# A change to a kernel

A Trainium2 kernel in raw Bass. Each change is traced through the code before it is run; then its result is given, and at the end why.

## The inputs

From the reference program:

~~~python
D_MODEL = 1024
BATCH = 1
SEQ = 512
DEPTH = 2
GRID_W = 64
CTX_LEN = 256
MLA_HEADS = 8
MLA_NOPE = 64
MLA_ROPE = 32
MLA_QK = MLA_NOPE + MLA_ROPE
MLA_V = 64
MLA_Q_RANK = 768
MLA_KV_RANK = 256
MLA_WIDTH = MLA_HEADS * MLA_V
MLA_SCALE = 1.0 / math.sqrt(MLA_QK)
NA_HEADS = 4
NA_HEAD_DIM = 64
NA_WIDTH = NA_HEADS * NA_HEAD_DIM
NA_WIN_R = 8
NA_WIN_C = 16
NA_SCALE = 1.0 / math.sqrt(NA_HEAD_DIM)
POOL_WINDOWS = (2, 4, 8, 16)
POOL_GROUPS = 4
POOL_GROUP_DIM = 64
POOL_WIDTH = POOL_GROUPS * POOL_GROUP_DIM
MIX_WIDTH = MLA_WIDTH + NA_WIDTH + POOL_WIDTH
IN_COLS = MLA_Q_RANK + MLA_KV_RANK + MLA_ROPE + 3 * NA_WIDTH + POOL_WIDTH
D_FF = 2816
N_MOD = 9
ROPE_BASE = 10000.0
Q_BLOCK = 128
EPS = 1e-6
kernel_name = "hybrid_mla_natten_pool_macaron_dit"
_drawn_inputs = setup_inputs
def setup_inputs(seed: int = 0) -> dict:
    key = jax.random.key(seed)
    ks = jax.random.split(key, 24)
    f32 = jnp.float32
    L = DEPTH
    def nrm(k, shape, s):
        return jax.random.normal(k, shape, f32) * s
    return {
        "x": nrm(ks[0], (BATCH, SEQ, D_MODEL), 1.0),
        "c": nrm(ks[1], (BATCH, D_MODEL), 1.0),
        "ctx": nrm(ks[2], (BATCH, CTX_LEN, D_MODEL), 1.0),
        "c_ctx": nrm(ks[3], (D_MODEL,), 1.0),
        "w_mod": nrm(ks[4], (L, D_MODEL, N_MOD * D_MODEL), 0.5 * D_MODEL ** -0.5),
        "b_mod": nrm(ks[5], (L, N_MOD * D_MODEL), 0.02),
        "w_ffn_gate": nrm(ks[6], (L, 2, D_MODEL, D_FF), D_MODEL ** -0.5),
        "w_ffn_up": nrm(ks[7], (L, 2, D_MODEL, D_FF), D_MODEL ** -0.5),
        "w_ffn_down": nrm(ks[8], (L, 2, D_FF, D_MODEL), D_FF ** -0.5),
        "w_in": nrm(ks[9], (L, D_MODEL, IN_COLS), D_MODEL ** -0.5),
        "g_cq": 1.0 + nrm(ks[10], (L, MLA_Q_RANK), 0.05),
        "w_q_up": nrm(ks[11], (L, MLA_Q_RANK, MLA_HEADS * MLA_QK), MLA_Q_RANK ** -0.5),
        "g_ckv": 1.0 + nrm(ks[12], (L, MLA_KV_RANK), 0.05),
        "w_kv_up": nrm(ks[13], (L, MLA_KV_RANK, MLA_HEADS * (MLA_NOPE + MLA_V)), MLA_KV_RANK ** -0.5),
        "g_mla_q": 1.0 + nrm(ks[14], (L, MLA_QK), 0.05),
        "g_mla_k": 1.0 + nrm(ks[15], (L, MLA_QK), 0.05),
        "g_na_q": 1.0 + nrm(ks[16], (L, NA_HEAD_DIM), 0.05),
        "g_na_k": 1.0 + nrm(ks[17], (L, NA_HEAD_DIM), 0.05),
        "na_rpb": nrm(ks[18], (L, NA_HEADS, 2 * NA_WIN_R - 1, 2 * NA_WIN_C - 1), 0.1),
        "w_pool": nrm(ks[19], (L, POOL_GROUPS, POOL_GROUP_DIM, POOL_GROUP_DIM), POOL_GROUP_DIM ** -0.5),
        "pool_scale": 1.0 + nrm(ks[20], (L, POOL_WIDTH), 0.05),
        "w_out": nrm(ks[21], (L, MIX_WIDTH, D_MODEL), MIX_WIDTH ** -0.5),
    }
def setup_inputs(seed=0):
    import zlib
    import numpy as np
    out = dict(_drawn_inputs(seed))
    spreads = {}
    factors = {'ctx': 3.042,
     'g_cq': 8.0,
     'g_ckv': 8.0,
     'g_mla_q': 8.0,
     'g_mla_k': 8.0,
     'g_na_q': 8.0,
     'g_na_k': 8.0,
     'na_rpb': 25.055,
     'pool_scale': 5.949}
    for name, (base, spread) in spreads.items():
        noise = np.random.default_rng([zlib.crc32(name.encode()), seed]).standard_normal(out[name].shape)
        drawn = base * np.exp(spread * noise) if base else spread * noise
        out[name] = __import__('jax').numpy.asarray(drawn.astype(out[name].dtype))
    for name, factor in factors.items():
        out[name] = (out[name] * factor).astype(out[name].dtype)
    return out
~~~

## The kernel

This version passes the check below. Parts that the changes do not touch are left out, as marked.

~~~python
from contextlib import ExitStack
import numpy as np
import concourse.bass as bass
from concourse import mybir
F32 = mybir.dt.float32
F32R = mybir.dt.float32r
ALU = mybir.AluOpType
ACT = mybir.ActivationFunctionType
AX_X = mybir.AxisListType.X
P = 128
D_MODEL = 1024
KD = D_MODEL // P
SEQ, CTX = 512, 256
TOK = SEQ + CTX
PARTS = ((0, SEQ), (SEQ, TOK))
DEPTH = 2
GRID_W = 64
MLA_HEADS, NOPE, ROPE, V_DIM = 8, 64, 32, 64
QK = NOPE + ROPE
Q_RANK, KV_RANK = 768, 256
MLA_SCALE = QK ** -0.5
NA_HEADS, NA_DIM, WIN_R, WIN_C = 4, 64, 8, 16
NA_WIDTH = NA_HEADS * NA_DIM
NA_SCALE = NA_DIM ** -0.5
POOL_G = 4
D_FF = 2816
HALF = D_FF // P // 2
N_MOD = 9
MOD_TILES = N_MOD * KD
EPS = 1e-6
NEG = -1.0e30
C_Q, C_KV, C_KR = 0, Q_RANK, Q_RANK + KV_RANK
C_QN = C_KR + ROPE
C_KN, C_VN, C_POOL = C_QN + NA_WIDTH, C_QN + 2 * NA_WIDTH, C_QN + 3 * NA_WIDTH
RPB_R, RPB_C = 2 * WIN_R - 1, 2 * WIN_C - 1
BIAS_SLOTS = RPB_R - 1
STATS = 6
V_BMOD, V_GCQ, V_GCKV, V_PSC, V_GQ, V_GK, V_GNQ, V_GNK, V_C = 0, 72, 78, 80, 82, 83, 84, 85, 86
PAD = 8
POOLW = PAD + CTX + PAD + SEQ + PAD
MIX_ORDER = [("pool", 0), ("cq", 0), ("cq", 1), ("cq", 2), ("wpool", 0), ("pool", 1), ("cq", 3), ("cq", 4), ("cq", 5),
             ("wpool", 1), ("ckv", 0), ("ckv", 1)]
MIX_COL = {"pool": C_POOL, "cq": C_Q, "ckv": C_KV}
# ... lines 44 to 51 left out
MIX_FEATURES = _n
def q_tiles(l):
    return (TOK if l < DEPTH - 1 else SEQ) // P
def units_of(l):
    tiles = TOK // P
    return [("qn", 0, t) for t in range(q_tiles(l))] + [("kn", 0, t) for t in range(tiles)] + \
        [("vn", 0, t) for t in range(tiles)] + [("q", g, t) for g in range(2) for t in range(q_tiles(l))] + \
        [("kv", 0, t) for t in range(tiles)]
UNITS = [units_of(l) for l in range(DEPTH)]
KQ, KKV = Q_RANK // P, KV_RANK // P
HALF_Q = MLA_HEADS // 2 * QK
KV_COLS = MLA_HEADS * (NOPE + V_DIM)
VN_PITCH = NA_WIDTH + ROPE
WREG = 2 * 2304
PIECES = [("qn", KD, 2560, NA_WIDTH, c * P, P) for c in range(2)] + [("kn", KD, 0, NA_WIDTH, c * P, P) for c in range(2)] + \
# ... lines 67 to 69 left out
T_P = len(MIX_ORDER)
T_WO = T_P + len(PIECES)
PIECE_OF = {"qn": (0, 2, 2560, NA_WIDTH, NA_WIDTH, KD), "kn": (2, 4, 0, NA_WIDTH, NA_WIDTH, KD),
            "vn": (4, 7, 2304, VN_PITCH, VN_PITCH, KD), "q0": (7, 9, 0, HALF_Q, HALF_Q, KQ),
            "q1": (9, 11, 2304, HALF_Q, HALF_Q, KQ), "kv": (11, 13, 0, KV_COLS, KV_COLS, KKV)}
SPLIT_AT = {("qn", 0, 0): 2, ("qn", 0, 1): 3, ("kn", 0, 0): 4, ("kn", 0, 1): 5, ("kn", 0, 2): 6, ("vn", 0, 0): 7,
            ("vn", 0, 1): 8, ("q", 0, 0): 9, ("q", 0, 1): 10, ("q", 1, 0): 11, ("q", 1, 1): 12}
REGION_AFTER = {2: ("ckv", 1), 4: "qn", 7: "kn", 9: "vn", 11: "q0"}
FF_TILES = 2 * (2 * HALF + KD)
WIDTHS = []
FF_T0, FF_O0, MIX_T0, MIX_O0 = [], [], [], []
N_START = SEQ // P + CTX // P + 2
# ... lines 82 to 94 left out
N_TILES, O_END = len(WIDTHS), _o
class Nth:
    def __init__(self, i, stride, const):
        if isinstance(i, int):
            i, stride, const = 0, 0, i * stride + const
        self.i, self.stride, self.const = i, stride, const
    def __add__(self, k):
        return Nth(self.i, self.stride, self.const + k)
    def _at(self, stride, const):
        return self.i * stride + const if stride else const
    def n(self, plus=0):
        return self._at(self.stride, self.const + plus)
    def half(self, plus=0, times=1):
        assert self.stride % 2 == 0
        return self._at(self.stride // 2 * times, (self.const // 2 + plus) * times)
    @property
    def odd(self):
        assert self.stride % 2 == 0
        return self.const % 2
def steps(eng, a, b):
    if b - a == 1:
        yield a
    else:
        with eng.Fori(a, b) as i:
            yield i
def width(t0, stride, a, b):
    w = {WIDTHS[t0 + stride * i] if t0 + stride * i < N_TILES else 0 for i in range(a, b)}
    assert len(w) == 1
    return w.pop()
START_MOD = 2 * KD
MOD_GROUP = 4
FF_SEGS = [
# ... lines 127 to 131 left out
def last_pair(inst, half):
    return max((v0 + b - 1 for _, b, _, v0 in FF_SEGS[inst][half] if v0 is not None), default=None)
FF_EXTRA = [[19, 31], [None] * 2, [None] * 2, [None] * 2]
def program(nc, x, c, ctx_in, c_ctx, w_mod, b_mod, w_gate, w_up, w_down, w_in, g_cq, w_q_up, g_ckv, w_kv_up,
            g_mla_q, g_mla_k, g_na_q, g_na_k, na_rpb, w_pool, pool_scale, w_out,
            k_ident, k_cos, k_sin, k_invcnt, out, na_bias):
    with ExitStack() as ctx:
        def sem(name):
            return ctx.enter_context(nc.semaphore(name))
        base = (nc.sbuf_base + 63) // 64 * 64
        place = {}
        def sb(name, shape, dt, at=None, off=0):
            nonlocal base
            size = int(np.prod(shape[1:])) * 4
            if at is None:
                start, base = base, base + (size + 31) // 32 * 32
            else:
                start = place[at][0] + off
                assert off + size <= place[at][1] + 0, (name, off, size, place[at])
            place[name] = (start, size)
            return nc.alloc_sbuf_tensor_at(name, shape, dt, offset=start)
# ... lines 153 to 176 left out
        na_st = sb("na_st", [P, 3, NA_WIDTH], F32, "scratch", TOK * 4)
        sqk = sb("sqk", [P, 2, MLA_HEADS * NOPE], F32, "scratch", 0)
        sg = sb("sg", [P, TOK], F32, "scratch", 0)
        sf = sb("sf", [P, TOK], F32, "scratch", 2 * TOK * 4)
        q_f = sb("q_f", [P, MLA_HEADS, TOK], F32, "harea", 0)
        k_f = sb("k_f", [P, MLA_HEADS, TOK], F32, "harea", KD * TOK * 4)
        q_st = sb("q_st", [P, 3, HALF_Q], F32, "harea", KD * TOK * 4)
        turned = sb("turned", [P, 2, MLA_HEADS // 2 * ROPE], F32, "harea", (KD * TOK + 3 * HALF_Q) * 4)
        k_st = sb("k_st", [P, 3, MLA_HEADS * QK], F32, "wring", hi_at + 2304 * 4)
        RQ, RK = Q_RANK // P, KV_RANK // P
        cq_hi = sb("cq_hi", [P, RQ, TOK], F32R, "sarea", 0)
# ... lines 188 to 193 left out
        vn_f = sb("vn_f", [P, TOK // P, NA_WIDTH], F32, "sarea", na_at + 4 * TOK * 4)
        v_both = sb("v_both", [P, TOK // P, MLA_HEADS, 2 * V_DIM], F32R, "sarea", 0)
        y_f = sb("y_f", [P, 6, TOK], F32, "harea", KD * TOK * 4)
        vn_both = [sb(f"vn_both{i}", [P, TOK // P, 2, 2 * NA_DIM], F32R, at, off * TOK * 4)
# ... lines 198 to 225 left out
        kr_tmp = sb("kr_tmp", [P, SEQ // P, ROPE], F32, "mod_acc", 2 * (TOK // P) * ROPE * 4)
        u_stat = sb("u_stat", [P, 2, 4, MLA_HEADS], F32)
        c_stat = sb("c_stat", [P, 7, 8], F32)
        stat = sb("stat", [P, STATS, 3], F32)
# ... lines 230 to 240 left out
        pair = [ctx.enter_context(nc.psum_tensor(f"pair{i}", [P, 1024], F32)) for i in range(2)]
        pmid = ctx.enter_context(nc.psum_tensor("pmid", [P, 1024], F32))
        psum2 = ctx.enter_context(nc.psum_tensor("psum2", [P, 1024], F32))
        mod_row_ps = [x[0:2, a:a + MOD_GROUP * P] for x in (pmid, psum2) for a in (0, 512)]
        x_loaded, const_loaded = sem("x_loaded"), sem("const_loaded")
        vec_zero, vec_loaded = sem("vec_zero"), sem("vec_loaded")
        gain_scaled = sem("gain_scaled")
        const_set, cs_ready, vec_half_ready = sem("const_set"), sem("cs_ready"), sem("vec_half_ready")
        w_loaded = [sem("w_loaded0"), sem("w_loaded1")]
        w_hi_done, w_lo_done = sem("w_hi_done"), sem("w_lo_done")
        acc_done = sem("acc_done")
        acc_free = [sem("acc_free0"), sem("acc_free1")]
        mod_loaded, mod_step, mod_summed, mod_pair_read = (
            sem(f"mod_{k}") for k in ("loaded", "step", "summed", "pair_read"))
        mod_first_loaded = [sem(f"mod_first_loaded{i}") for i in range(START_MOD // MOD_GROUP)]
        mod_done, mod_row_act, mod_row_dve = sem("mod_done"), sem("mod_row_act"), sem("mod_row_dve")
        mod_turned, mod_started = sem("mod_turned"), sem("mod_started")
        mv_ready = sem("mv_ready")
        gate_ready = sem("gate_ready")
        n_sq, n_acc, n_sum, n_std, n_rstd = (sem(f"n_{k}") for k in ("sq", "acc", "sum", "std", "rstd"))
        n_bc, n_t, n_hi, n_lo = (sem(f"n_{k}") for k in ("bc", "t", "hi", "lo"))
        s_hi_done = sem("s_hi_done")
        bias_neg, bias_filled, bias_stored = sem("bias_neg"), sem("bias_filled"), sem("bias_stored")
        table_loaded, turn_ready = sem("table_loaded"), sem("turn_ready")
        inv_loaded = sem("inv_loaded")
        pads_set, pool_step, pool_hi_done, pool_lo_done = (
            sem(n) for n in ("pads_set", "pool_step", "pool_hi_done", "pool_lo_done"))
        c_sq, c_added, c_hi, c_sum, c_read, c_root = (sem(f"c_{k}") for k in ("sq", "added", "hi", "sum", "read", "root"))
        u_sq, u_sum, u_std, u_rec, u_t = (sem(f"u_{k}") for k in ("sq", "sum", "std", "rec", "t"))
        k_summed, k_refined = sem("k_summed"), sem("k_refined")
        kr_out, kr_sq, kr_sum, kr_turn = (sem(f"kr_{k}") for k in ("out", "sq", "sum", "turn"))
        q_part, q_turned, k_staged = sem("q_part"), sem("q_turned"), sem("k_staged")
        ev_dve, ev_act = sem("ev_dve"), sem("ev_act")
        w_loaded_pool = sem("w_loaded_pool")
        a_hi, a_lo, v_hi_done = sem("a_hi"), sem("a_lo"), sem("v_hi_done")
        a_s, a_max, a_exp, a_rsum, a_copied, a_t, a_pth, a_ptl, a_pv, a_out = (
            sem(f"a_{k}") for k in ("s", "max", "exp", "rsum", "copied", "t", "pth", "ptl", "pv", "out"))
        a_added = sem("a_added")
        bias_hi_done, bias_lo_done, ident_ready = sem("bias_hi_done"), sem("bias_lo_done"), sem("ident_ready")
        a_latent_t, a_latent_hi, a_latent_lo = (sem(f"a_latent_{k}") for k in ("t", "hi", "lo"))
        tt_loaded = [sem("tt_loaded0"), sem("tt_loaded1")]
        y_hi_done, y_lo_done, y_last_done = sem("y_hi_done"), sem("y_lo_done"), sem("y_last_done")
        s_lo_done = sem("s_lo_done")
        out_staged, out_stored = sem("out_staged"), [sem("out_stored0"), sem("out_stored1")]
        def load(eng, t, src, dst):
            if not (t.stride == 0 and t.const < 2):
                eng.wait_ge(w_lo_done, t.n(-1))
            eng.dma_start(dst, src).then_inc(w_loaded[t.odd], 16)
        def split_hi(eng, t, w, done, raw=w_raw):
            if w == 0:
                return
            if done is not None:
                eng.wait_ge(acc_done, done.n(1))
            eng.wait_ge(w_loaded[t.odd], t.half(1, 16))
            eng.activation(w_hi[:, t.odd, 0:w], raw[:, t.odd, 0:w], ACT.Copy).then_inc(w_hi_done, 1)
        def split_lo(eng, t, w, raw=w_raw):
            if w == 0:
                return
            eng.wait_ge(w_hi_done, t.n(1))
            eng.tensor_tensor(w_lo[:, t.odd, 0:w], raw[:, t.odd, 0:w], w_hi[:, t.odd, 0:w].bitcast(F32),
                              ALU.subtract).then_inc(w_lo_done, 1)
        def read_out(o):
            return o.half(1)
        def product(eng, t, o, chunks, lhs, rhs, cols):
            products(eng, [(t, o, lhs)], chunks, rhs, cols)
        def products(eng, outs, chunks, rhs, cols, before_chunk=None):
            for t, o, _ in outs:
                if t is not None:
                    eng.wait_ge(w_lo_done, t.n(1))
                eng.wait_ge(acc_free[o.odd], o.half())
            for k in range(chunks):
                if before_chunk:
                    before_chunk(k)
                first, end = k == 0, k == chunks - 1
                for _, o, lhs in outs:
                    wh, wl = lhs(k)
                    for a, b in cols:
                        (rh, rl), dst = rhs(k, a, b), pair[o.odd][0:wh.shape[-1], a:b]
                        eng.matmul(dst, wh, rh, start=first, stop=False)
                        eng.matmul(dst, wh, rl, start=False, stop=False)
                    for a, b in cols:
                        (rh, rl), dst = rhs(k, a, b), pair[o.odd][0:wh.shape[-1], a:b]
                        last = eng.matmul(dst, wl, rh, start=False, stop=end)
                    if end:
                        last.then_inc(acc_done, 1)
        def wtile(t, per=P):
            return lambda k: (w_hi[:, t.odd, k * per:(k + 1) * per], w_lo[:, t.odd, k * per:(k + 1) * per])
        def h_moving(k, a, b):
            return h_hi[:, k, a:b], h_lo[:, k, a:b]
        def q_cols(l):
            return PARTS if l < DEPTH - 1 else PARTS[:1]
        def q_width(l):
            return q_cols(l)[-1][1]
        def mix_cols(l, kind):
            return q_cols(l) if kind in ("pool", "wpool", "cq") else PARTS
        norms = []
        def norm_bases(q):
            return sum(n["chunks"] for n in norms[:q]), sum(n["chunks"] + 1 for n in norms[:q])
        def norm_square(eng, q, k):
            n, (_, a0) = norms[q], norm_bases(q)
            w = n["w"]
            if n["after"]:
                eng.wait_ge(n_lo, n["after"])
            if not (a0 == 0 and k.const == 0):
                eng.wait_ge(n_acc, k.n(a0))
            eng.activation(sq[:, k.odd, 0:w], n["src"](k.n()), ACT.Square).then_inc(n_sq, 1)
        def norm_clear(eng, q):
            if q:
                eng.wait_ge(n_sum, q)
            eng.memset(acc[:, 0:norms[q]["w"]], 0.0).then_inc(n_acc, 1)
        def norm_add(eng, q, k):
            w, (b0, a0) = norms[q]["w"], norm_bases(q)
            eng.wait_ge(n_sq, k.n(norms[q]["squares"] + 1))
            eng.wait_ge(n_acc, k.n(a0 + 1))
            eng.tensor_tensor(acc[:, 0:w], acc[:, 0:w], sq[:, k.odd, 0:w], ALU.add).then_inc(n_acc, 1)
        def norm_sum(eng, q):
            n, (_, a0) = norms[q], norm_bases(q)
            eng.wait_ge(n_acc, a0 + n["chunks"] + 1)
            for tc in range(n["w"] // P):
                last = eng.matmul(n["psum"][:, tc:tc + 1], acc[:, tc * P:(tc + 1) * P], ones[:, 0:1], start=True, stop=True)
            last.then_inc(n_sum, 1)
        def norm_std(eng, q):
            n = norms[q]
            m = n["w"] // P
            eng.wait_ge(n_sum, q + 1)
            if q:
                eng.wait_ge(n_rstd, q)
            eng.activation(nstat[:, 0, 0:m], n["psum"][:, 0:m], ACT.Sqrt, bias=eps[:, 0:1],
                           scale=1.0 / (n["chunks"] * P)).then_inc(n_std, 1)
        def norm_rstd(eng, q):
            m = norms[q]["w"] // P
            eng.wait_ge(n_std, q + 1)
            if q:
                eng.wait_ge(n_bc, q)
            eng.reciprocal(nstat[:, 1, 0:m], nstat[:, 0, 0:m]).then_inc(n_rstd, 1)
        def norm_spread(eng, q):
            n = norms[q]
            eng.wait_ge(n_rstd, q + 1)
            for tc in range(n["w"] // P):
                last = eng.matmul(n["psum"][:, tc * P:(tc + 1) * P], nstat[:, 1, tc:tc + 1].broadcast_to([P, P]),
                                  ident[:, :], start=True, stop=True)
            last.then_inc(n_bc, 1)
        def norm_scale(eng, q, k):
            n, (b0, _) = norms[q], norm_bases(q)
            if k == 0:
                eng.wait_ge(n_bc, q + 1)
                eng.wait_ge(n_acc, n["adds"])
            if b0 + max(0, k - 1):
                eng.wait_ge(n_lo, b0 + max(0, k - 1))
            for p, (a, b) in enumerate(PARTS):
                if a >= n["w"]:
                    continue
                last = eng.scalar_tensor_tensor(sq[:, k % 2, a:b], n["src"](k)[:, a:b], n["scale"](k, p),
                                                n["psum"][:, a:b], ALU.mult, ALU.mult)
            last.then_inc(n_t, 1)
        def norm_hi(eng, q, k):
            n, (b0, _) = norms[q], norm_bases(q)
            eng.wait_ge(n_t, b0 + k + 1)
            for p, (a, b) in enumerate(PARTS):
                if a < n["w"]:
                    last = eng.activation(n["hi"][:, k, a:b], sq[:, k % 2, a:b], ACT.Identity, bias=n["shift"](k, p))
            last.then_inc(n_hi, 1)
        def norm_lo(eng, q, k):
            n, (b0, _) = norms[q], norm_bases(q)
            eng.wait_ge(n_hi, b0 + k + 1)
            for p, (a, b) in enumerate(PARTS):
                if a < n["w"]:
                    last = eng.scalar_tensor_tensor(n["lo"][:, k, a:b], sq[:, k % 2, a:b], n["shift"](k, p),
                                                    n["hi"][:, k, a:b].bitcast(F32), ALU.add, ALU.subtract)
            last.then_inc(n_lo, 1)
        def x_norm_pe(eng, q):
            norm_sum(eng, q)
            norm_spread(eng, q)
        def x_norm_act(eng, q):
            norm_std(eng, q)
            eng.wait_ge(mv_ready, norms[q]["mods"])
            for k in range(KD):
                norm_hi(eng, q, k)
        def x_norm_dve(eng, q):
            norm_rstd(eng, q)
            eng.wait_ge(mv_ready, norms[q]["mods"])
            for k in range(KD + 1):
                if k < KD:
                    norm_scale(eng, q, k)
                if k:
                    norm_lo(eng, q, k - 1)
        def x_chunk(k, w):
            return xT[:, k, 0:w] if isinstance(k, int) else xT[:, bass.ds(k, 1), 0:w].rearrange("p a t -> p (a t)")
        def add_norm(**n):
            b0, a0 = norm_bases(len(norms))
            norms.append(dict(dict(squares=b0, after=b0, adds=a0 + n["chunks"] + 1), **n))
        X_NORM = {}
# ... lines 433 to 441 left out
        def mod_ready(eng, tiles):
            eng.wait_ge(mod_started, 1)
            if tiles > START_MOD:
                eng.wait_ge(mod_pair_read, tiles // 2 - PAIR_0)
        def mod_vectors(eng, l, b):
            mod_ready(eng, l * MOD_TILES + (3 * b + 2) * KD)
            for which, group, add in ((0, 3 * b + 1, 1.0), (1, 3 * b, 0.0)):
                u = l * MOD_TILES + group * KD
                for j in range(2):
                    eng.scalar_tensor_tensor(mv[:, which, :, j], mod[:, u:u + KD, j], add,
                                             vecs[:, l, V_BMOD + group * KD:V_BMOD + (group + 1) * KD],
                                             ALU.add, ALU.add).then_inc(mv_ready, 1)
        def gate_vectors(eng, l, b):
            mod_ready(eng, l * MOD_TILES + (3 * b + 3) * KD)
            group, u = 3 * b + 2, l * MOD_TILES + (3 * b + 2) * KD
            bias = vecs if b == 1 else vecs_half
            for j in range(2):
                eng.scalar_tensor_tensor(mv[:, 2, :, j], mod[:, u:u + KD, j], 1.0 if b == 1 else 0.5,
                                         bias[:, l, V_BMOD + group * KD:V_BMOD + (group + 1) * KD],
                                         ALU.mult, ALU.add).then_inc(gate_ready, 1)
            eng.wait_ge(gate_ready, 2 * (3 * l + b + 1))
        def mod_product(eng, n):
            eng.wait_ge(mod_first_loaded[n], 16)
            for k in range(KD):
                last = eng.matmul(mod_row_ps[n], cs[:, k, :], mod_first[:, k, n * MOD_GROUP * P:(n + 1) * MOD_GROUP * P],
                                  start=k == 0, stop=k == KD - 1)
            last.then_inc(mod_done, 1)
        def mod_turn(eng):
            eng.wait_ge(mod_row_act, START_MOD // MOD_GROUP // 2)
            eng.wait_ge(mod_row_dve, START_MOD // MOD_GROUP // 2)
            for u in range(START_MOD):
                row = mod_rows[0:2, u // MOD_GROUP, u % MOD_GROUP * P:(u % MOD_GROUP + 1) * P]
                last = eng.transpose(pmid[:, 2 * u:2 * u + 2], row, ident[0:2, 0:2])
            last.then_inc(mod_turned, 1)
        MOD_ORDER = [1, 3, 0, 2]
        def mod_row_wait(eng, n):
            eng.wait_ge(mod_done, MOD_ORDER.index(n) + 1)
        PAIR_0, PAIR_STEPS = START_MOD // 2, 2 * KD
        def mod_load(eng, l, v):
            if not (v.stride == 0 and v.const == PAIR_0):
                eng.wait_ge(mod_step, v.n(-PAIR_0) * PAIR_STEPS)
            src = w_mod[l].rearrange("(k p) (t m) -> p k t m", p=P, m=2 * P)[:, :, v.n(-l * MOD_TILES // 2), :]
            eng.dma_start(mod_raw[:, :, :], src).then_inc(mod_loaded, 16)
# ... lines 485 to 498 left out
        def mod_sum(eng, v):
            eng.wait_ge(mod_step, v.n(1 - PAIR_0) * PAIR_STEPS)
            if not (v.stride == 0 and v.const == PAIR_0):
                eng.wait_ge(mod_pair_read, v.n(-PAIR_0))
            for m in range(2):
                for j in range(2):
                    last = eng.transpose(pmid[:, (2 * m + j) * P:(2 * m + j + 1) * P], mod_acc[:, j, m * P:(m + 1) * P],
                                         ident[:, :])
            last.then_inc(mod_summed, 1)
        def mod_pair_out(eng, v):
            eng.wait_ge(mod_summed, v.n(1 - PAIR_0))
            eng.tensor_reduce(mod[:, bass.ds(v.n() * 2, 2), :], pmid[:, 0:4 * P].rearrange("p (a b k) -> p a b k", a=2, b=2),
                              AX_X, ALU.add).then_inc(mod_pair_read, 1)
        NEXT_BLOCK = {0: (0, 1), 1: (1, 0), 2: (1, 1)}
        def ff_cols(inst):
            return PARTS[:1] if inst == 3 else PARTS
# ... lines 515 to 546 left out
        def ff_up_load(eng, inst, half, i):
            l, fi = divmod(inst, 2)
            for j, w in enumerate((w_gate, w_up)):
                t = Nth(i, 2, FF_T0[inst] + 30 * half + j)
                src = w[l, fi].rearrange("(k p) (f m) -> p k f m", p=P, m=P)
                load(eng, t, src[:, :, i + half * HALF, :], w_raw[:, t.odd, 0:KD * P].rearrange("p (k m) -> p k m", m=P))
        def ff_down_load(eng, inst, half, i):
            l, fi = divmod(inst, 2)
            for j in range(2):
                t = Nth(i, 2, FF_T0[inst] + 30 * half + 2 * HALF + j)
                src = w_down[l, fi].rearrange("(f p) (d m) -> p f d m", p=P, m=P)
                load(eng, t, src[:, half * HALF:(half + 1) * HALF, i * 2 + j, :],
                     w_raw[:, t.odd, :].rearrange("p (k m) -> p k m", m=P))
        def first_loads(eng, b):
            if b is None:
                return
            if b[:2] == "ff":
                ff_up_load(eng, int(b[2]), 0, 0)
            else:
                for n in range(2):
                    mix_tile_load(eng, int(b[3]), n)
# ... lines 568 to 587 left out
        def ff_act(eng, inst):
            w = ff_cols(inst)[-1][1]
            eng.preload_act_table_set("silu_and_others")
            for half in range(2):
                n0, o0 = FF_T0[inst] + 30 * half, FF_O0[inst] + 30 * half
                s0 = (2 * inst + half) * HALF
                for a, b, _, _ in FF_SEGS[inst][half]:
                    for i in steps(eng, a, b):
# ... lines 596 to 600 left out
                        eng.activation(s_hi[:, bass.ds(i, 1), 0:w].rearrange("p a t -> p (a t)"), sf[:, 0:w],
                                       ACT.Copy).then_inc(s_hi_done, 1)
                        split_hi(eng, t + 3, width(n0 + 3, 2, a, b), o + 1)
                squares = half == 1 and inst < 3
# ... lines 605 to 619 left out
        def residual(eng, o, d, cols):
            eng.wait_ge(acc_done, o.n(1))
            for p, (a, b) in enumerate(cols):
                last = eng.scalar_tensor_tensor(
                    xT[:, bass.ds(d, 1), a:b].rearrange("p a t -> p (a t)"), pair[o.odd][:, a:b],
                    mv[:, 2, bass.ds(d, 1), p], xT[:, bass.ds(d, 1), a:b].rearrange("p a t -> p (a t)"),
                    ALU.mult, ALU.add)
            last.then_inc(acc_free[o.odd], 1)
# ... lines 628 to 677 left out
        def mo(l, kind, c=0):
            return Nth(0, 1, MIX_O0[l] + (MIX_FEATURES + len(UNITS[l]) if kind == "wo" else MIX_OUT[kind, c]))
        def mix_outs(l, n):
            kind, c = MIX_ORDER[n]
            return [mo(l, "y", 2 * c), mo(l, "y", 2 * c + 1)] if kind == "wpool" else [mo(l, kind, c)]
        def uo(l, u):
            return Nth(0, 1, MIX_O0[l] + MIX_FEATURES + u)
        def unit_key(unit):
            return f"q{unit[1]}" if unit[0] == "q" else unit[0]
        def last_unit(l, key):
            return max(u for u, unit in enumerate(UNITS[l]) if unit_key(unit) == key)
        def first_unit(l, kind):
            return min(u for u, unit in enumerate(UNITS[l]) if unit[0] == kind)
        TURNS = {"qn": 1, "kn": 1, "vn": 0, "q": 1, "kv": 2}
        NORMED, TURN_AT, EV_DVE, EV_ACT, Q_UNITS, TURN_EV = [[], []], [[], []], [0], [0], [0], [[], []]
# ... lines 693 to 710 left out
        BANKS = [pmid[:, 0:512], pmid[:, 512:1024], psum2[:, 0:512], psum2[:, 512:1024]]
        C_READS = 5
        def turn_bank(l, u, b=0):
            return BANKS[(TURN_AT[l][u] - TURN_AT[l][0] + b) % 4]
        def mod_pairs_before(l):
            lasts = [last_pair(i, half) for i in range(2 * l + 1) for half in range(2)] + \
                [v for i in range(2 * l + 1) for v in FF_EXTRA[i]]
            return max(v for v in lasts if v is not None) + 1 - PAIR_0
# ... lines 719 to 758 left out
        def latent_sum(eng, l, acc_x, w, dst, added):
            eng.wait_ge(c_added, 6 * l + added)
            for tc in range(w // P):
                last = eng.matmul(dst[:, tc:tc + 1], acc_x[:, tc * P:(tc + 1) * P], ones[:, 0:1], start=True, stop=True)
            last.then_inc(c_sum, 1)
# ... lines 764 to 804 left out
        def y_cols(l):
            return q_cols(l)
# ... lines 807 to 835 left out
        def wo_load(eng, l, t, raw=w_raw):
            d = t.n(-(MIX_T0[l] + T_WO))
            src = w_out[l].rearrange("(k p) (d m) -> p k d m", p=P, m=P)[:, :, d, :]
            load(eng, t, src, raw[:, t.odd, 0:KD * P].rearrange("p (k m) -> p k m", m=P))
        def mix_sp(eng, l):
# ... lines 841 to 852 left out
            for i in range(2):
                for j in range(2):
                    if i:
                        eng.wait_ge(a_s, ATT_C0[l] + 4 * nb + (nb // 2) * j + SEQ // P)
                    eng.dma_start(na_tt[:, j, :], na_bias[l, 2 * i + j]).then_inc(tt_loaded[j], 16)
            eng.wait_ge(a_s, ATT_C0[l] + group_first(l, MLA_HEADS + 1))
            for j in range(2):
                wo_load(eng, l, Nth(j, 1, MIX_T0[l] + T_WO), wo_first)
            eng.wait_ge(a_out, (ATT_C0[l] + 6 * nb) // 2)
            for i in steps(eng, 1, KD // 2):
                for j in range(2):
                    wo_load(eng, l, Nth(i, 2, MIX_T0[l] + T_WO + j))
        def piece_views(l, p):
            _, chunks, off, pitch, c0, m = PIECES[p]
            t = Nth(0, 1, MIX_T0[l] + T_P + p)
            hi, lo = (x[:, off:off + chunks * pitch].rearrange("p (k m) -> p k m", k=chunks)[:, :, c0:c0 + m]
                      for x in (reg_hi, reg_lo))
            return t, w_raw[:, t.odd, 0:chunks * m].rearrange("p (k m) -> p k m", k=chunks), hi, lo
        def piece_hi(eng, l, p):
            t, raw, hi, _ = piece_views(l, p)
            after = REGION_AFTER.get(p)
            if after is not None:
                eng.wait_ge(acc_done, (mo(l, *after) if isinstance(after, tuple) else uo(l, last_unit(l, after))).n(1))
            eng.wait_ge(w_loaded[t.odd], t.half(1, 16))
            eng.activation(hi, raw, ACT.Copy).then_inc(w_hi_done, 1)
        def piece_lo(eng, l, p):
            t, raw, hi, lo = piece_views(l, p)
            eng.wait_ge(w_hi_done, t.n(1))
            eng.tensor_tensor(lo, raw, hi.bitcast(F32), ALU.subtract).then_inc(w_lo_done, 1)
        def latent(l, kind, c):
            if kind == "cq":
                return 8 * l + c, 6 * l + c - 1, q_width(l), acc_q, cq_hi, cq_lo, vecs[:, l, V_GCQ + c:V_GCQ + c + 1]
            return 8 * l + 6 + c, 6 * l + 5, TOK, acc_k, ck_hi, ck_lo, vecs[:, l, V_GCKV + c:V_GCKV + c + 1]
        def unit_squares(kind, nu):
            if kind == "kv":
                return sqk[:, nu % 2, :].rearrange("p (h d) -> p h d", d=NOPE)
            d = QK if kind == "q" else NA_DIM
            return sqt[:, nu % 2, 0:4 * d].rearrange("p (h d) -> p h d", d=d)
        def unit_heads(kind, o):
            if kind == "kv":
                return pair[o.odd][:, :].rearrange("p (h d) -> p h d", d=NOPE + V_DIM)[:, :, 0:NOPE]
            d = QK if kind == "q" else NA_DIM
            return pair[o.odd][:, 0:4 * d].rearrange("p (h d) -> p h d", d=d)
        def unit_values(o):
            return pair[o.odd][:, :].rearrange("p (h d) -> p h d", d=NOPE + V_DIM)[:, :, NOPE:]
        def token_values(half, t):
            return v_both[:, t, :, half * V_DIM:(half + 1) * V_DIM]
        def pool_parts(l):
            return ((0, SEQ, 2 * PAD + CTX), (SEQ, TOK, PAD))[:len(q_cols(l))]
        def mix_act(eng, l):
            t0 = MIX_T0[l]
            x_norm_act(eng, X_NORM[l, 1])
            for n, (kind, c) in enumerate(MIX_ORDER):
# ... lines 906 to 911 left out
                if kind in ("cq", "ckv"):
# ... lines 913 to 921 left out
                    eng.wait_ge(gain_scaled, 4)
                    eng.activation(hi[:, c, 0:w], pair[o.odd][:, 0:w], ACT.Copy, scale=gain).then_inc(c_hi, 1)
                if n + 2 < T_P:
                    split_hi(eng, t + 2, WIDTHS[t0 + n + 2], outs[-1])
# ... lines 926 to 928 left out
            for s in range(len(units) + 2):
                if s < len(units):
                    (kind, g, t), o, nu = units[s], uo(l, s), NORMED[l][s]
                    eng.wait_ge(acc_done, o.n(1))
                    if kind == "vn":
                        eng.activation(kr_t[:, t, :], pair[o.odd][:, NA_WIDTH:VN_PITCH], ACT.Copy).then_inc(kr_out, 1)
                        if t == TOK // P - 1:
                            eng.wait_ge(kr_out, TOK // P * (l + 1))
# ... lines 937 to 1140 left out
        def pool_steps(l, chunks):
            return 12 * l + (0, 5, 12)[chunks]
        PARTS_TURNED = [0, 5 + 3 * 2 * (SEQ // P)]
        def turned_halves(eng, dst, src, table, h, part):
            view = lambda x: x.rearrange("p t (a h d) -> p t a h d", a=2, h=2)
            eng.tensor_tensor(view(dst)[:, :, :, h, :], view(src)[:, :, :, 1 - h, :], table(h), ALU.mult).then_inc(part, 1)
# ... lines 1147 to 1199 left out
        def mix_pool(eng, l):
            done = pool_steps(l, 0)
            for c in range(2):
                first = mo(l, "pool", 0).const if c == 0 else mo(l, "y", 1).const + 1
                eng.wait_ge(acc_done, first)
                if c == 1:
                    eng.wait_ge(pool_lo_done, 2 * l + 1)
# ... lines 1207 to 1234 left out
        def att_chunks(l):
            return 12 if l < DEPTH - 1 else 8
        ATT_C0 = [0, 6 * 12]
        ATT_SPLITS = 22
        def chunk_info(l, c):
            pair_n, c = divmod(c, att_chunks(l))
            per = att_chunks(l) // 2
            j, q0 = c // per, (c % per) * P
            kind, i = ("mla", pair_n) if pair_n < 4 else ("na", pair_n - 4)
            return kind, i, j, q0, (PARTS if q0 < SEQ else PARTS[1:])
        def n_chunks(l):
            return 6 * att_chunks(l)
        def att_group(l, c):
            kind, i, j, q0, _ = chunk_info(l, c)
            return (2 * i + j, q0 == 0) if kind == "mla" else (MLA_HEADS + i, q0 == 0 and j == 0)
        def group_first(l, g):
            per = att_chunks(l) // 2
            return g * per if g < MLA_HEADS else (MLA_HEADS + 2 * (g - MLA_HEADS)) * per
        GROUPS = MLA_HEADS + 2
        def splits(g, w=TOK):
            qh, ql, kh, kl = att_set[g % 2]
            if g < MLA_HEADS:
                return 2 * g, [(q_f[0:QK, g, 0:w], qh[0:QK, 0:w], ql[0:QK, 0:w]), (k_f[0:QK, g, :], kh[0:QK, :], kl[0:QK, :])]
            i = g - MLA_HEADS
            values = vn_f[:, :, i * P:(i + 1) * P].rearrange("p k (j d) -> p k j d", j=2)
            return 2 * MLA_HEADS + 3 * i, [(na_f[:, i, 0:w], qh[:, 0:w], ql[:, 0:w]), (na_f[:, i + 2, :], kh[:, :], kl[:, :]),
                                           (values, vn_both[i][:, :, :, 0:NA_DIM], vn_both[i][:, :, :, NA_DIM:])]
        def biased(l, c):
            kind, _, _, q0, _ = chunk_info(l, c)
            return kind == "na" and q0 < SEQ
        def bias_tables(l, c):
            kind, i, j, _, _ = chunk_info(l, c)
            return 4 * l + 2 * i + j + 1
        def bias_at(l, s):
            nb = att_chunks(l)
            per = nb // 2
            return {2: (0, 0), 4: (0, 1), 4 * nb + per + 2: (1, 0), 5 * nb + 2: (1, 1)}.get(s)
        def latent_parts(l, c):
            return sum(1 for layer in range(l + 1) for x in range(c if layer == l else n_chunks(layer))
                       if chunk_info(layer, x)[3] < SEQ)
        Y_ORDER = [0, 1, 2, 3, 6, 7, 4, 5]
        def y_split_at(l, s):
            pair_n, at = divmod(s, att_chunks(l))
            return {1: [0], 2: [1], 3: [2], 4: [3, 6, 7], 5: [4]}.get(pair_n, []) if at == 7 else []
        def y_done(l, k):
            return (ATT_C0[l] + (k + 1) * att_chunks(l)) // 2
        def y_src(k, w):
            return y_f[:, k, 0:w] if k < 6 else yp_f[:, k - 6, 0:w]
        def y_hi(eng, l, k):
            w = y_cols(l)[-1][1]
            eng.activation(h_hi[:, k, 0:w], y_src(k, w), ACT.Copy).then_inc(y_hi_done, 1)
        def wait_if(eng, semaphore, value):
            if value > 0:
                eng.wait_ge(semaphore, value)
        def attention_pe(eng, l):
            c0, n = ATT_C0[l], n_chunks(l)
            for u in (len(UNITS[l]) - 2, len(UNITS[l]) - 1):
                eng.wait_ge(acc_free[uo(l, u).odd], read_out(uo(l, u)))
            eng.wait_ge(ev_act, EV_ACT[l + 1])
            eng.wait_ge(ident_ready, 1)
            for s in range(n + 4):
                if s < n:
                    kind, i, j, q0, keys = chunk_info(l, s)
                    g, new = att_group(l, s)
                    qh, ql, kh, kl = att_set[g % 2]
                    rows = slice(0, QK) if kind == "mla" else slice(j * NA_DIM, (j + 1) * NA_DIM)
                    if new:
                        eng.wait_ge(a_lo, ATT_SPLITS * l + splits(g)[0] + len(splits(g)[1]))
                    wait_if(eng, a_exp, c0 + s - 1)
                    if biased(l, s):
                        eng.wait_ge(bias_lo_done, bias_tables(l, s))
                    for a, b in keys:
                        dst, q = pair[s % 2][:, a:b], slice(q0, q0 + P)
                        eng.matmul(dst, qh[rows, q], kh[rows, a:b], start=True, stop=False)
                        eng.matmul(dst, qh[rows, q], kl[rows, a:b], start=False, stop=False)
                        if biased(l, s) and a == 0:
                            first = (BIAS_SLOTS // 2 - 1 - 2 * (q0 // P)) * GRID_W
                            for table in (na_hi, na_lo):
                                eng.matmul(dst, ident_r[:, :], table[:, j, first:first + SEQ], start=False, stop=False)
                        last = eng.matmul(dst, ql[rows, q], kh[rows, a:b], start=False, stop=True)
                    last.then_inc(a_s, 1)
                if 2 <= s < n + 2:
                    c = s - 2
                    keys = chunk_info(l, c)[4]
                    eng.wait_ge(a_exp, c0 + c + 1)
                    for part, (a, b) in enumerate(PARTS):
                        if a < keys[0][0]:
# ... lines 1322 to 1324 left out
                        else:
                            wait_if(eng, a_ptl, c0 + c)
                        for k in range(a // P, b // P):
                            last = eng.transpose(pmid[:, k * P:(k + 1) * P], prob[:, c % 3, k * P:(k + 1) * P], ident[:, :])
                        last.then_inc((a_latent_t, a_t)[part], 1)
                if s >= 4:
# ... lines 1331 to 1333 left out
                    if part == 0:
                        eng.wait_ge(a_ptl, c0 + 2 * b + 2)
                        wait_if(eng, a_out, c0 // 2 + b - 1)
                        eng.wait_ge(a_rsum, c0 + 2 * b + 2)
                        for h in range(2):
                            at = (b % 2) * 512 + (2 + h) * P
# ... lines 1340 to 1342 left out
                    dst = psum2[:, (b % 2) * 512:(b % 2) * 512 + 2 * P].rearrange("p (c q) -> p c q", c=2)
                    slots = slice(2 * (b % 2), 2 * (b % 2) + 2)
                    for k in kc[:len(kc) // 2] if part == 0 else kc[len(kc) // 2:]:
                        ph, pl = pt_hi[:, k, slots, :], pt_lo[:, k, slots, :]
                        first, end = k == kc[0], k == kc[-1]
                        if first:
                            eng.matmul(dst, vals[:, k, :], ph, start=True, stop=False)
                        last = eng.matmul(dst[0:V_DIM], vals[:, k, 0:V_DIM], pl, start=False, stop=False)
                        if not first:
                            last = eng.matmul(dst, vals[:, k, :], ph, start=False, stop=end)
                    if part:
                        last.then_inc(a_pv, 1)
        def attention_split_hi(eng, l, g, which=slice(None)):
            for src, hi, lo in splits(g, q_width(l))[1][which]:
                eng.activation(hi, src, ACT.Copy).then_inc(a_hi, 1)
        def attention_act(eng, l):
            c0, n = ATT_C0[l], n_chunks(l)
            eng.wait_ge(ev_dve, EV_DVE[l + 1])
            for s in range(n + 5):
                for k in y_split_at(l, s):
                    if k < 6:
                        eng.wait_ge(a_out, y_done(l, k))
                    y_hi(eng, l, k)
                if 2 <= s < n + 2:
                    c = s - 2
                    if c >= 4:
                        eng.wait_ge(a_pv, c0 // 2 + (c - 4) // 2 + 1)
                    for a, b in chunk_info(l, c)[4]:
                        if a == 0:
                            eng.wait_ge(a_latent_t, latent_parts(l, c) + 1)
                        else:
                            eng.wait_ge(a_t, c0 + c + 1)
                        eng.activation(pt_hi[:, a // P:b // P, c % 4, :],
                                       pmid[:, a:b].rearrange("p (k q) -> p k q", q=P),
                                       ACT.Copy).then_inc(a_latent_hi if a == 0 else a_pth, 1)
                if s >= 5 and s % 2 and s < n + 4:
                    b = (s - 5) // 2
                    kind, i, j, q0, _ = chunk_info(l, 2 * b)
                    r, other, bank = slice(j * 64, j * 64 + 64), slice(64 - j * 64, 128 - j * 64), (b % 2) * 512
                    eng.wait_ge(a_pv, c0 // 2 + b + 1)
                    eng.activation(y_f[r, i if kind == "mla" else 4 + i, q0:q0 + 2 * P], psum2[other, bank:bank + 2 * P],
                                   ACT.Copy).then_inc(a_copied, 1)
                if s < n:
                    kind, i, j, q0, keys = chunk_info(l, s)
                    a, b = keys[0][0], TOK
                    eng.wait_ge(a_max, c0 + s + 1)
                    wait_if(eng, a_t, c0 + s - 2)
                    eng.activation(prob[:, s % 3, a:b], pair[s % 2][:, a:b], ACT.Exp, bias=stat[:, s % STATS, 0:1], accum_out=stat[:, s % STATS, 1:2]).then_inc(a_exp, 1)
                if bias_at(l, s):
                    i, j = bias_at(l, s)
                    eng.wait_ge(tt_loaded[j], 16 * (2 * l + i + 1))
                    eng.activation(na_hi[:, j, :], na_tt[:, j, :], ACT.Copy).then_inc(bias_hi_done, 1)
                for delay in range(3):
                    g, new = att_group(l, s - delay) if 0 <= s - delay < n else (0, False)
                    if new and g + 1 < GROUPS:
                        if delay == 0:
                            eng.wait_ge(a_s, c0 + s)
                        attention_split_hi(eng, l, g + 1, slice(delay, delay + 1))
        def attention_pool(eng, l):
            n, w = n_chunks(l), y_cols(l)[-1][1]
            def split(g):
                first, operands = splits(g, w)
                for m, (src, hi, lo) in enumerate(operands):
                    if g == 0 and m == 1:
                        continue
                    eng.wait_ge(a_hi, ATT_SPLITS * l + first + m + 1)
                    eng.tensor_tensor(lo, src, hi.bitcast(F32), ALU.subtract).then_inc(a_lo, 1)
            split(0)
            for s in range(n):
                g, new = att_group(l, s)
                if new and g + 1 < GROUPS:
                    split(g + 1)
                for k in y_split_at(l, s):
                    eng.wait_ge(y_hi_done, KD * l + Y_ORDER.index(k) + 1)
                    eng.tensor_tensor(h_lo[:, k, 0:w], y_src(k, w), h_hi[:, k, 0:w].bitcast(F32), ALU.subtract)\
                       .then_inc(y_lo_done, 1)
        def attention_dve(eng, l):
            c0, n = ATT_C0[l], n_chunks(l)
            src, hi, lo = splits(0)[1][1]
            eng.wait_ge(a_hi, ATT_SPLITS * l + 2)
            eng.tensor_tensor(lo, src, hi.bitcast(F32), ALU.subtract).then_inc(a_lo, 1)
            for s in range(n + 5):
                if s < n:
                    a, b = chunk_info(l, s)[4][0][0], TOK
                    eng.wait_ge(a_s, c0 + s + 1)
                    eng.tensor_reduce(stat[:, s % STATS, 0:1], pair[s % 2][:, a:b], AX_X, ALU.max, negate=True).then_inc(a_max, 1)
                if s >= 6 and s % 2 == 0:
                    b = (s - 6) // 2
                    kind, i, j, q0, _ = chunk_info(l, 2 * b)
                    r, bank = slice(j * 64, j * 64 + 64), (b % 2) * 512
                    y = y_f[r, i if kind == "mla" else 4 + i, q0:q0 + 2 * P]
                    eng.wait_ge(a_copied, c0 // 2 + b + 1)
                    eng.tensor_tensor(y, y, psum2[r, bank:bank + 2 * P], ALU.add).then_inc(a_added, 1)
                    eng.wait_ge(a_added, c0 // 2 + b + 1)
                    eng.tensor_tensor(y, y, psum2[r, bank + 2 * P:bank + 4 * P], ALU.mult).then_inc(a_out, 1)
                if bias_at(l, s):
                    i, j = bias_at(l, s)
                    eng.wait_ge(bias_hi_done, 4 * l + 2 * i + j + 1)
                    eng.tensor_tensor(na_lo[:, j, :], na_tt[:, j, :], na_hi[:, j, :].bitcast(F32), ALU.subtract)\
                       .then_inc(bias_lo_done, 1)
                if 2 <= s < n + 2:
                    c = s - 2
                    for a, b in chunk_info(l, c)[4]:
                        if a == 0:
                            eng.wait_ge(a_latent_hi, latent_parts(l, c) + 1)
                        else:
                            eng.wait_ge(a_pth, c0 + c + 1)
                        eng.tensor_tensor(pt_lo[:, a // P:b // P, c % 4, :],
                                          pmid[:, a:b].rearrange("p (k q) -> p k q", q=P),
                                          pt_hi[:, a // P:b // P, c % 4, :].bitcast(F32), ALU.subtract)\
                           .then_inc(a_latent_lo if a == 0 else a_ptl, 1)
                if 1 <= s <= n and s % 2 == 0:
                    c = s - 1
                    eng.wait_ge(a_exp, c0 + c + 1)
                    if c >= STATS:
                        eng.wait_ge(a_pv, c0 // 2 + (c - STATS) // 2 + 1)
                    two = slice((c - 1) % STATS, (c - 1) % STATS + 2)
                    eng.reciprocal(stat[:, two, 2:3], stat[:, two, 1:2]).then_inc(a_rsum, 2)
        blocks = ["ff0", "mix0", "ff1", "ff2", "mix1", "ff3"]
# ... lines 1462 to 1464 left out
        def first_mod_load(eng, n):
            cols = slice(n * MOD_GROUP * P, (n + 1) * MOD_GROUP * P)
            eng.dma_start(mod_first[:, :, cols], w_mod[0].rearrange("(k p) m -> p k m", p=P)[:, :, cols])\
               .then_inc(mod_first_loaded[n], 16)
# ... lines 1469 to 1508 left out
        N_VEC = 2 + DEPTH * 10
        @block.gpsimd
        def _(pool):
# ... lines 1512 to 1525 left out
            for par in range(2):
                slots = slice(1 - par, 1 - par + BIAS_SLOTS)
                for lh in steps(pool, 0, heads):
                    first, n = WIN_C // 2, GRID_W - WIN_C + 1
                    at = windows[par, lh, first, 0, 0]
                    dst = bass.AP(at.tensor, at.offset, [[BIAS_SLOTS * GRID_W + 1, n], [GRID_W, BIAS_SLOTS], [1, WIN_C]])
                    row = table[lh, slots, WIN_C - 1 - WIN_C // 2:2 * WIN_C - 1 - WIN_C // 2]
# ... lines 1533 to 1581 left out
        def _(act):
            for n in range(1, START_MOD // MOD_GROUP, 2):
                first_mod_load(act, n)
            act.wait_ge(const_loaded, 16)
            act.activation(ident_r[:, :], ident[:, :], ACT.Copy).then_inc(ident_ready, 1)
            act.wait_ge(acc_free[0], 1)
            for j in range(2):
# ... lines 1589 to 1594 left out
            for n in MOD_ORDER[1::2]:
                mod_row_wait(act, n)
                act.activation(mod_rows[0:2, n, :], mod_row_ps[n], ACT.Copy).then_inc(mod_row_act, 1)
            for t in range(2):
                split_hi(act, Nth(t, 1, 0), WIDTHS[t], None)
# ... lines 1600 to 1655 left out
_INS = ["x", "c", "ctx", "c_ctx", "w_mod", "b_mod", "w_ffn_gate", "w_ffn_up", "w_ffn_down", "w_in", "g_cq", "w_q_up",
# ... lines 1657 to 1677 left out
def kernel(**inputs):
# ... lines 1679 to 1682 left out
    for name, value in [(n, inputs[n]) for n in _INS] + list(constants().items()):
        a = np.ascontiguousarray(value)
        arrays[f"in_{name}"] = a
        args.append(nc.dram_tensor(f"in_{name}", a.shape, mybir.dt.from_np(a.dtype), kind="ExternalInput").ap())
    args.append(nc.dram_tensor("out", (1, SEQ, D_MODEL), F32, kind="ExternalOutput").ap())
    args.append(nc.dram_tensor("na_bias", (DEPTH, NA_HEADS, P, BIAS_SLOTS * GRID_W), F32, kind="Internal").ap())
# ... lines 1689 to 1691 left out
~~~

## The check

Each version is built for the chip and then run in the instruction-level simulator with its race detector on. The run must end, and the outputs must be finite and agree with the reference within bounds. A version can fail by a data race, a semaphore race, a deadlock, NaN or inf, wrong values, a read of memory that it has not written, or a refusal by the build. The simulator fills memory that was never written with NaN and refuses most reads of bytes that still belong to an earlier tile.

## Change 1, to the kernel above

~~~diff
--- before.py
+++ after.py
@@ -275,7 +275,7 @@
         a_hi, a_lo, v_hi_done = sem("a_hi"), sem("a_lo"), sem("v_hi_done")
         a_s, a_max, a_exp, a_rsum, a_copied, a_t, a_pth, a_ptl, a_pv, a_out = (
             sem(f"a_{k}") for k in ("s", "max", "exp", "rsum", "copied", "t", "pth", "ptl", "pv", "out"))
-        a_added = sem("a_added")
+        a_added, a_vn = sem("a_added"), sem("a_vn")
         bias_hi_done, bias_lo_done, ident_ready = sem("bias_hi_done"), sem("bias_lo_done"), sem("ident_ready")
         a_latent_t, a_latent_hi, a_latent_lo = (sem(f"a_latent_{k}") for k in ("t", "hi", "lo"))
         tt_loaded = [sem("tt_loaded0"), sem("tt_loaded1")]
@@ -1392,12 +1392,9 @@
                     i, j = bias_at(l, s)
                     eng.wait_ge(tt_loaded[j], 16 * (2 * l + i + 1))
                     eng.activation(na_hi[:, j, :], na_tt[:, j, :], ACT.Copy).then_inc(bias_hi_done, 1)
-                for delay in range(3):
-                    g, new = att_group(l, s - delay) if 0 <= s - delay < n else (0, False)
-                    if new and g + 1 < GROUPS:
-                        if delay == 0:
-                            eng.wait_ge(a_s, c0 + s)
-                        attention_split_hi(eng, l, g + 1, slice(delay, delay + 1))
+                g, new = att_group(l, s - 2) if 2 <= s < n + 2 else (0, False)
+                for src, hi, lo in splits(g + 1)[1][2:] if new and g + 1 < GROUPS else []:
+                    eng.activation(hi, src, ACT.Copy).then_inc(a_vn, 1)
         def attention_pool(eng, l):
             n, w = n_chunks(l), y_cols(l)[-1][1]
             def split(g):
@@ -1405,12 +1402,18 @@
                 for m, (src, hi, lo) in enumerate(operands):
                     if g == 0 and m == 1:
                         continue
-                    eng.wait_ge(a_hi, ATT_SPLITS * l + first + m + 1)
+                    if g and m < 2:
+                        eng.tensor_copy(hi, src).then_inc(a_hi, 1)
+                    if m < 2:
+                        eng.wait_ge(a_hi, 2 * GROUPS * l + 2 * g + m + 1)
+                    else:
+                        eng.wait_ge(a_vn, 2 * l + g - MLA_HEADS + 1)
                     eng.tensor_tensor(lo, src, hi.bitcast(F32), ALU.subtract).then_inc(a_lo, 1)
             split(0)
             for s in range(n):
                 g, new = att_group(l, s)
                 if new and g + 1 < GROUPS:
+                    eng.wait_ge(a_s, ATT_C0[l] + max(s, 1))
                     split(g + 1)
                 for k in y_split_at(l, s):
                     eng.wait_ge(y_hi_done, KD * l + Y_ORDER.index(k) + 1)
@@ -1419,7 +1422,7 @@
         def attention_dve(eng, l):
             c0, n = ATT_C0[l], n_chunks(l)
             src, hi, lo = splits(0)[1][1]
-            eng.wait_ge(a_hi, ATT_SPLITS * l + 2)
+            eng.wait_ge(a_hi, 2 * GROUPS * l + 2)
             eng.tensor_tensor(lo, src, hi.bitcast(F32), ALU.subtract).then_inc(a_lo, 1)
             for s in range(n + 5):
                 if s < n:
~~~

### Trace

1. Hunks in order.
 - Semaphores: adds `a_vn` beside `a_added`.
 - `attention_act`: the three-delay split of group g+1 on ScalarE goes. Only `splits(g + 1)[1][2:]`, the values of groups 8 and 9, stays at `s - 2`, counted on `a_vn`.
 - `attention_pool`, inner: for g ≥ 1 and m < 2 GpSimd writes `hi` (F32R, `att_set[g % 2]`) with `tensor_copy` and increments `a_hi`. The waits become `2 * GROUPS * l + 2 * g + m + 1`, or `a_vn`.
 - `attention_pool`, outer: adds `wait_ge(a_s, ATT_C0[l] + max(s, 1))` before `split(g + 1)`.
 - `attention_dve`: the base 22·l becomes 20·l.

2. Count of `a_hi` per layer. `GROUPS` = 10. Group 0's two `hi` copies are issued in left-out lines. The old DVE wait of `ATT_SPLITS * l + 2` and the Pool skip of m=1 at g=0 fix them at two. The Pool adds 2 for each of groups 1..9, which is 18, so a layer holds 20 = `2 * GROUPS`. Group 1 waits for 3 then 4, group 8 for 17 then 18, and group 9 for 19 then 20. In layer 1 the DVE waits for 22 and group 1 for 23. Each wait equals the running total just after its own copy. Any left-out wait on `a_hi` cannot be seen.

3. Count of `a_lo`. Group 0 gives 2 (one Pool, one DVE), groups 1..7 give 14, and groups 8 and 9 give 6, so 22. `attention_pe` still waits `ATT_SPLITS * l + splits(g)[0] + len(...)`: group 1 for 4, group 8 for 19, group 9 for 22. `splits(8)[0]` is 16 and `splits(9)[0]` is 19, so the old base is right here while `first` is simply no longer used for `a_hi`.

4. `a_hi` now has two producers. Could a Pool increment satisfy the DVE wait for 2, in place of ScalarE's second? Pool's first copy is in `split(1)` at s=0, behind `a_s >= C0 + max(0, 1)` = C0+1. Chunk 0's matmuls stand behind `a_lo >= 22l + 2`, which needs the DVE's subtract, itself behind `a_hi >= 20l + 2`. The Pool copy therefore comes after both ScalarE increments and after the DVE wait. `max(s, 1)` closes this exactly.

5. Across layers: could ScalarE's layer 1 group 0 increments meet Pool's layer 0 wait for 20? Layer 0's group 9 matmuls need `a_lo` 22, which needs that wait passed. Attention then runs through `a_s`, `a_max` and ScalarE's exp for the last chunk before ScalarE can reach layer 1. The order is fixed.

6. Overwrite of `att_set`. Group g+1 uses the set of group g−1. At layer 0 group 1 becomes new at s=6: Pool waits `a_s >= 6`, meaning chunks 0..5 (group 0) have been multiplied, then writes set 0 for group 2. Middle: group 5 at s=30 waits 30, and group 4's chunks 24..29 are finished. Last: group 8 at s=48 waits 48, covering group 7, and writes set 1 for group 9. In layer 1 per=4 and the base is 72, so group 1 at s=4 waits 76. All readers of both `hi` and `lo` are done.

7. The first write of set 1, at s=0. The placement of `att_set` is left out. Does something of the mix block still use the bytes? `a_s >= C0+1` follows `acc_free` for the last two units, `ev_act >= EV_ACT[l + 1]`, Pool's own `a_lo` and the DVE's `a_lo`. The DVE one is the first instruction of `attention_dve`, after its unit work, as ScalarE/VectorE queues are strict FIFO by the Trainium skill's PSUM page. Evacuated `q_f` and `k_f` are covered by the same chain, so the new reads of `q_f[0:QK, 1, 0:w]` are ordered too.

8. Same-engine read after write on the Pool: `tensor_copy(hi, src)` followed by a subtract reading `hi`. The skill's GPSIMD page says consecutive Pool instructions are no barrier between cores and a completion wait is needed. Here the `a_hi` wait for the copy's own count stands between them. The next copy (m=1) writes `kh`, disjoint from `qh` and `ql`.

9. Values. ScalarE at s=`group_first(7)`+2 = 44 (layer 0) finds g=7 new and copies `vn_both[0]`, `a_vn`=1; at s=50 it copies `vn_both[1]`, `a_vn`=2. For groups up to 7, `[2:]` is empty. Pool waits `2l + g - 7`: 1 and 2, then 3 and 4 in layer 1. At group 0 the case m=2 never arises. The removed delay-0 `a_s` wait does not expose this copy: ScalarE has already passed `a_max >= c0 + s + 1` for its exp at that s, which is later. PE sees the copy through `a_vn`, Pool's `a_lo`, and its own wait.

10. Deadlock. Pool's `split(8)` blocks at its third operand until ScalarE's s=44, which needs chunk 44's scores. Those are in group 7, whose `a_lo` 16 was produced by `split(7)` at s=36. `split(9)` needs s=50, in group 8, whose split is complete. The Pool also blocks on `y_hi_done`: layer 1 s=15, k=0 needs ScalarE s=15, inside group 3, split at s=8. Then `split(5)` at s=16 follows, and PE needs it only at s=20. At s=39 k=3, 6, 7 come after `split(9)` at s=32. No cycle appears.

11. Aliases of the sources. `y_f` lies on `k_f` (both at `KD * TOK * 4` of `harea`). Does ScalarE write `y_f[:, i]` before Pool has read `k_f[:, i]`? For i=1 the first write needs `a_pv` of a group 2 chunk, which needs `a_lo` of group 2, produced after all of group 1's Pool reads. For i=5 group 9 is running. If `h_hi` shares the start of `harea`, its k=6, 7 writes fall at s=55, after group 7's split. Pool reading the source twice changes nothing, since its last read is still counted by `a_lo`.

12. Legality and values. All operands of the new copy are SBUF, on partitions 0..95 or 0..127; no PSUM is touched. Pool already writes F32R into `lo` through `tensor_tensor`, so an F32R output is in use there. The split relies on the copy rounding to F32R as ScalarE's does; the subtraction is taken from the stored `hi`, so any rounding the copy does is compensated by `lo`. The Trainium skill does not say how GpSimd rounds F32R, which is a remaining risk. One more semaphore, `a_vn`, is taken.

13. Late loads: `wo_load` goes after `a_s` reaches `group_first(9)`. Set 1 is still live for group 9's matmuls then, so `wo_first` could not have sat there already; the `hi` writer's engine does not alter that.

14. Weighing: the riskiest new access is Pool's `tensor_copy` into `att_set[1]` at s=0, closed by `eng.wait_ge(a_s, ATT_C0[l] + max(s, 1))`. The counts on `a_hi`, `a_vn` and `a_lo` agree in both layers. The remaining doubt lies in left-out uses of `a_hi` and the rounding of the copy. The forecast is a pass.

Verdict before the run: it passes the check (chance of passing: 86 in 100).

### Result

The version passed the check. It also gave the right result on a Trainium2 chip.

## Why change 1 passed

A near version failed with a data race:

~~~text
RaceCondition: Single-core race (core 0)
WRITE(qs_hi1_104) without proper synchronization with prior op READ(ck_hi_82) which is PE instruction #4691, but this WRITE is only synchronized with PE instructions through #4686.
Prior Instruction I-4497 :  PE Matmult out=[dt.float32@pair0_set+512:[[1024, 128], [1, 512]]] in=[dt.float32r@reg_lo_55_set+512:[[4608, 128], [1, 512]], dt.float32r@ck_hi_82_set+512:[[1536, 128], [1, 128]]] start_tensor_calc=False stop_tensor_calc=False tile_size=(128, 128) tile_position=(0, 0) 
Current Instruction I-1322 :  PL TensorCopy out=[dt.float32r@qs_hi1_104_set:[[768, 96], [1, 768]]] in=[dt.float32@q_f_75_set+768:[[6144, 96], [1, 768]]]  update:S[a_hi]++1
~~~

From that version to this one (the hunks that bear on the fault; 4 others are left out):

~~~diff
--- before.py
+++ after.py
@@ -1411,5 +1414,5 @@
                 g, new = att_group(l, s)
                 if new and g + 1 < GROUPS:
-                    wait_if(eng, a_s, ATT_C0[l] + s)
+                    eng.wait_ge(a_s, ATT_C0[l] + max(s, 1))
                     split(g + 1)
                 for k in y_split_at(l, s):
~~~

The most fragile place is the first Pool `tensor_copy` for group 1, at s=0, into `att_set[1]`. The message shows that `qs_hi1` shares bytes with `ck_hi`, which PE still reads as the stationary operand of a matmul into `pair0`, likely a kv unit.

In the near version the only new guard was `wait_if(eng, a_s, ATT_C0[l] + s)`. The racing write is 768 wide, so it is layer 0. There the value is 0 and no wait is issued. Pool's knowledge of PE ended at #4686, short of read #4691. In layer 1 the value would be 72, which layer 0 already supplies (not run).

`eng.wait_ge(a_s, ATT_C0[l] + max(s, 1))` demands chunk 0's scores. PE issues those after the unit matmuls, and the TensorE page says matmuls complete in program order, so every `ck_hi` read is over. That rule, with the code, decides the case.

Before the change ScalarE made this copy. Its `a_s` wait was also 0 at s=0; `a_max >= c0 + s + 1`, earlier on its queue, protected it.

The same line keeps Pool's increment from meeting the DVE wait for `a_hi`. `a_vn` removes a second mix of producers on `a_hi`. The message shows neither.

The trace in hindsight. The forecast was right. Step 7 decided it: it asked whether the mix block still uses set 1's bytes at s=0 and closed that with `a_s >= C0+1`. Step 4 closed the semaphore side with the same line.

The recount gives 20 increments of `a_hi`, 22 of `a_lo` and 2 of `a_vn` per layer, and copies at s=44 and s=50 in layer 0.

Step 7 could not see the placement; the message supplies the alias, `qs_hi1` on `ck_hi`. Steps 2, 11 and 13 also leaned on left-out lines. The pass settles the doubts over other `a_hi` waits and, with the right result on the chip, over GpSimd's F32R copy in step 12.

To carry over. When a copy moves to another engine, list the waits the old queue gave it for free, and evaluate the new wait's threshold at the first trip of each layer: a value of 0, or one met by the previous layer, orders nothing against readers of aliased bytes.
